# A change to a kernel

A Trainium2 kernel in raw Bass. Each change is traced through the code before it is run; then its result is given, and at the end why.

## The inputs

From the reference program:

~~~python
D_MODEL = 1024
BATCH = 1
SEQ = 512
DEPTH = 2
N_MIXERS = 2
CONV_CHANNELS = D_MODEL
CONV_WIDTH = 31
HEAD_DIM = 64
HEADS_PER_GROUP = 4
DILATION_PAIRS = ((128, 1), (512, 4), (2048, 16))
N_GROUPS = len(DILATION_PAIRS)
N_HEADS = N_GROUPS * HEADS_PER_GROUP
D_ATTN = N_HEADS * HEAD_DIM
N_BUCKETS = 32
REL_MAX_DISTANCE = 2048
D_FF = -(-8 * D_MODEL // (3 * 256)) * 256
EPS = 1e-6
N_CONV_LAYERS = (DEPTH + 1) // 2
N_ATTN_LAYERS = DEPTH // 2
NEG_INF = -1e30
DEPTH_2 = 1
RET_HEADS = 8
DSA_HEADS = 8
RET_WIDTH = RET_HEADS * HEAD_DIM
DSA_WIDTH = DSA_HEADS * HEAD_DIM
MIX_WIDTH = RET_WIDTH + DSA_WIDTH
IDX_HEADS = 8
IDX_DIM = 64
TOPK_MAX = 256
RET_CHUNK = 128
Q_BLOCK = 128
D_FF_2 = 2816
CONV_WIDTH_2 = 3
ROPE_THETA = 10000.0
IN_SIZES = (RET_WIDTH, RET_WIDTH, RET_WIDTH, RET_WIDTH,
            DSA_WIDTH, HEAD_DIM, HEAD_DIM,
            IDX_HEADS * IDX_DIM, IDX_DIM, IDX_HEADS)
_drawn_inputs = setup_inputs
def setup_inputs(seed=0):
    out = dict(first_inputs(seed))
    for name, value in second_inputs(seed + 1).items():
        if name != "x":
            out[name + "_2"] = value
    return out
def setup_inputs(seed=0):
    import zlib
    import numpy as np
    out = dict(_drawn_inputs(seed))
    spreads = {}
    factors = {'conv_b_pw1': 2.685,
     'conv_ln_b': 3.103,
     'mix_norm_post_2': 3.507,
     'ffn_norm_pre_2': 3.483,
     'ffn_norm_post_2': 5.084,
     'conv_b_2': 7.058}
    for name, (base, spread) in spreads.items():
        noise = np.random.default_rng([zlib.crc32(name.encode()), seed]).standard_normal(out[name].shape)
        drawn = base * np.exp(spread * noise) if base else spread * noise
        out[name] = __import__('jax').numpy.asarray(drawn.astype(out[name].dtype))
    for name, factor in factors.items():
        out[name] = (out[name] * factor).astype(out[name].dtype)
    return out
~~~

## The kernel

This version passes the check below. Parts that the changes do not touch are left out, as marked.

~~~python
import concourse.bass as bass
from concourse import mybir
from concourse.alu_op_type import AluOpType as ALU
from contextlib import ExitStack
F32 = mybir.dt.float32
F32R = mybir.dt.float32r
ACT = mybir.ActivationFunctionType
AX = mybir.AxisListType
P = 128
SEQ = 512
D_MODEL = 1024
DT = D_MODEL // P
CONV_WIDTH = 31
FF_TILES = 22
FF_HALF = FF_TILES // 2
# ... lines 16 to 25 left out
VECS = [("norm_mix0", 8), ("norm_mix1", 8), ("norm_ffn0", 8), ("norm_ffn1", 8), ("final", 8),
        ("b_pw1", 16), ("w_dw", CONV_WIDTH * 8), ("b_dw", 8), ("ln_g", 8), ("ln_b", 8), ("b_pw2", 8),
        ("mix_pre", 8), ("mix_post", 8), ("ffn_pre", 8), ("ffn_post", 8), ("conv3_w", 3 * 44), ("conv3_b", 44), ("masks", 8)]
# ... lines 29 to 39 left out
HD = 64
GROUP_HEADS = 4
BUCKETS = 32
NEG = -1e30
# ... lines 44 to 59 stand in the diff
        if 2 * t < GROUP_HEADS:
            jobs.append((t, [(0, 0, 128, [0]), (1, 128, 256, [0, 1])]))
            jobs.append((t, [(2, 0, 256, [1, 2]), (3, 256, 256, [2, 3])]))
        else:
# ... lines 64 to 80 left out
INP_KINDS = ["kv", "iq", "iq", "aq", "aq", "rk", "rq", "rv", "rk", "rq", "rv", "rg", "rg"]
INP_BANKS = [(2, 3), (0, 1), (6, 7)] + [(0, 1)] * 9 + [(0, 3)]
ROPE_UNITS = [j for j, k in enumerate(INP_KINDS) if k in ("iq", "rq", "rk", "aq")]
RAW_UNITS = [0] + ROPE_UNITS
SLOTS = 16
STAT_AT = SLOTS + 5
KV_AT = 2 * SLOTS + 4
# ... lines 88 to 98 left out
        self.name, self.n, self.kt, self.base = name, n, kt, base
# ... lines 100 to 102 left out
    def v(self, mult=1, add=0):
# ... lines 104 to 127 left out
def build(nc, a, out):
    layers, base = {}, 0
# ... lines 130 to 140 left out
    with ctx:
# ... lines 142 to 151 left out
        X = sb("X", [P, DT, SEQ])
# ... lines 153 to 163 left out
        R = sb("R", [P, SEQ])
        STD = sb("STD", [P, SEQ])
        ss_at = top[0]
        SSUM = sb("SSUM", [P, SEQ])
        SQ = sb("SQ", [P, 2, SEQ])
# ... lines 169 to 171 left out
        T_hid = sb("T_hid", [P, SEQ])
        FG = sb("FG", [P, DT])
# ... lines 174 to 179 left out
        PADDED = SEQ + CONV_WIDTH - 1 + 2
        U = sb("U", [P, DT, PADDED], at=arena)
        CV = sb("CV", [P, DT, SEQ], at=arena + 2 * FF_HALF * SEQ * 4)
# ... lines 183 to 199 left out
        onehot = sb("onehot", [BUCKETS + 1, 3, DIAG], at=h_at)
        table = sb("table", [BUCKETS + 1, 12], at=h_at + 4608)
        fvec = sb("fvec", [GROUP_HEADS, 3, DIAG], at=h_at + 8192)
        Y = sb("Y", [P, DT, SEQ], at=arena + 45056)
        GP = sb("GP", [P, 2, SEQ + 2], at=arena + 61440)
        AQ = sb("AQ", [P, 4, SEQ], at=arena)
        RQK = sb("RQK", [P, 8, SEQ], at=arena + 8192)
        RVT = sb("RVT", [P, 4, SEQ], at=arena + 24576)
        IQ = sb("IQ", [P, 4, SEQ], at=arena + 32768)
        OA = sb("OA", [P, 4, SEQ], at=arena + 32768)
        E2 = sb("E2", [P, 2, SEQ], at=arena + 40960)
        CS = sb("CS", [P, 2, SEQ], at=arena + 45056)
# ... lines 212 to 216 left out
        ISC = sb("ISC", [P, 3, SEQ], at=arena + 59392)
# ... lines 218 to 220 left out
        WK = sb("WK", [P, SEQ], at=arena + 65536)
# ... lines 222 to 225 left out
        NEGMAX = sb("NEGMAX", [P, 2, 2], at=arena + 69824)
        DEN = sb("DEN", [P, 2, 2], at=arena + 69856)
        RDEN = sb("RDEN", [P, 2, 2], at=arena + 69888)
# ... lines 229 to 235 stand in the diff
        D_lo = [sb(f"D_lo{i}", [P, CHUNK, P], F32R, at=w_at + 11264 * (3 + i) + 8192) for i in range(3)]
        tap_hi = sb("tap_hi", [P, CONV_WIDTH * DT], F32R, at=arena + 68352)
        tap_lo = sb("tap_lo", [P, CONV_WIDTH * DT], F32R, at=arena + 69344)
        T4 = [T_g, T_u, T_act, T_hid]
        LN_SQ = [SQ[:, 0, :], SQ[:, 1, :], T_u[:], T_act[:]]
        FIRST_SQ = [SSUM[:], SQ[:, 0, :], SQ[:, 1, :], T_g[:], T_u[:], T_act[:], T_hid[:], R[:]]
        bias_scratch = nc.dram_tensor("bias_scratch", (P, 12, DIAG), F32, kind="Internal").ap()
        bias_rows = nc.dram_tensor("bias_rows", (12, DIAG), F32, kind="Internal").ap()
        PS = [ctx.enter_context(nc.psum_tensor(f"PS{i}", [P, SEQ], F32)) for i in range(8)]
        AUX = PS[4:8]
        def vec(name, j, n=1):
            o = vec_at[name]
            if isinstance(j, At):
                return vecs[:, bass.ds(j.v(1, o), 1)]
            return vecs[:, o + j:o + j + 1]
        ident, ones, swap, dup, dupswap, headsum = (cmat[:, i, :] for i in range(6))
# ... lines 252 to 276 left out
        def sem(name):
            return ctx.enter_context(nc.semaphore(name))
        x_in = [sem(f"x_in{i}") for i in range(4)]
        vec_in = sem("vec_in")
# ... lines 281 to 289 left out
        acc_ready = sem("acc_ready")
        acc_free = sem("acc_free")
# ... lines 292 to 295 left out
        ss_made = sem("ss_made")
        stat_ready = sem("stat_ready")
        std_made = sem("std_made")
# ... lines 299 to 306 stand in the diff
        gate_in = sem("gate_in")
        gate_act = sem("gate_act")
        hid_made = sem("hid_made")
        hid_hi_made = sem("hid_hi_made")
        hid_lo_made = sem("hid_lo_made")
        pads_set = sem("pads_set")
        glu_made = sem("glu_made")
        conv_step = sem("conv_step")
        conv_made = sem("conv_made")
        ln_sum = sem("ln_sum")
# ... lines 317 to 419 left out
        conv_pe = sem("conv_pe")
        conv_pe_taken = sem("conv_pe_taken")
# ... lines 422 to 429 left out
        def _(sp):
# ... lines 431 to 445 left out
            def swap_halves(j):
                r = ROPE_UNITS.index(j)
                for i in range(2):
# ... lines 449 to 451 left out
                    src = T4[2 * (j % 2) + i]
# ... lines 453 to 513 left out
        def _(pe):
            def after(made, base):
                return lambda k: (made, base + k + 1)
            def product(b, kt, half, k, x_hi, x_lo, bank=None, first=0, last=None):
                dst = PS[2 * b + half if bank is None else bank]
# ... lines 519 to 549 left out
            def rms_sum(n):
# ... lines 551 to 553 left out
                nc.tensor.matmul(AUX[0][:], ones, SSUM[:], start=True, stop=True).then_inc(stat_ready, 1)
            def token_sum(n):
                pe.wait_ge(std_made, n)
                for part in range(3):
# ... lines 558 to 561 left out
                    src = (SSUM, SQ[:, 0, :], SQ[:, 1, :])[part]
# ... lines 563 to 566 left out
            def first_sum():
                pe.wait_ge(ss_made, SS_ADDS[MIX0])
                for b in range(4):
                    last = nc.tensor.matmul(AUX[0][:, b:b + 1], tokens(SSUM, b), ones[:, 0:1], start=(b == 0), stop=(b == 3))
                last.then_inc(stat_ready, 1)
            def token_spread(bank, made):
                for b in range(4):
                    last = nc.tensor.matmul(tokens(bank, b), R4[:, b:b + 1].to_broadcast([P, P]), ident, start=True, stop=True)
                last.then_inc(made, 1)
            def linear(name, x_hi=H_hi, x_lo=H_lo, ready=None, norm=None, beside_last=None):
                L = layers[name]
                def step(j):
                    first = j.i is None and j.c == 0
                    last = j.i is None and j.c == L.n - 1
                    unit(L, j, x_hi, x_lo, ready if first else None, None, beside_last if last else None)
# ... lines 582 to 585 left out
            def bias_products():
                pe.wait_ge(tab_in, 32)
                pe.wait_ge(pads_set, 2)
                pe.wait_ge(const2_in, 16)
                pe.wait_ge(acc_free, layers["pw2"].base)
                for g in range(3):
                    nc.tensor.matmul(PS[1 + g][0:GROUP_HEADS, 0:DIAG], table[:, GROUP_HEADS * g:GROUP_HEADS * (g + 1)],
                                     onehot[:, g, :], start=True, stop=True).then_inc(fvec_ps, 1)
            def conv_tap(n):
                m, t = PE_TAPS[n]
                p = [x for x, _ in PE_TILES].index(m)
                c, x = n // CHUNK, n % CHUNK
                if n == 0:
                    pe.wait_ge(std_made, 1)
# ... lines 600 to 612 stand in the diff
                    pe.wait_ge(first_lo, 1)
                if k == DT // 2:
                    pe.wait_ge(w_lo, 1)
                pe.wait_ge(h_lo_made, k + 1)
                for half in range(2):
                    last = product(0, L.kt, half, k, H_hi, H_lo)
                    if k == L.kt - 1:
                        last.then_inc(acc_ready, 1)
            for j in range(1, L.n):
                pe.wait_ge(w_lo, j + 1)
                if j >= 2:
                    pe.wait_ge(acc_free, j - 1)
                for half in range(2):
                    for k in range(L.kt):
                        last = product(j % 2, L.kt, half, k, H_hi, H_lo)
                        if k == L.kt - 1:
                            last.then_inc(acc_ready, 1)
                        g = SLOTS * j + 8 * half + k
                        if g == SUM0_AT:
                            first_sum()
# ... lines 633 to 646 stand in the diff
                if m == LN_PAIR:
                    pe.wait_ge(xc_made, DT + 1)
                else:
                    pe.wait_ge(xc_sq, m + 1)
                nc.tensor.matmul(PS[1][:], ones, LN_SQ[m % 4], start=(n == 0), stop=(n == len(LN_SUMS) - 1)).then_inc(ln_var_ready, 1)
            linear("pw2", HID_hi, HID_lo, ready=after(ln_lo_made, 0))
            def three_units(L):
                pe.wait_ge(w_lo, L.base + 2)
                pe.wait_ge(acc_free, L.base)
                for k in range(L.kt + 1):
                    if k < L.kt:
                        pe.wait_ge(h_lo_made, H_BASE[FFN_PRE] + k + 1)
                        for half in range(2):
                            last = product(L.base % 2, L.kt, half, k, H_hi, H_lo)
                            if k == L.kt - 1:
                                last.then_inc(acc_ready, 1)
                    if k:
                        last = product(1 - L.base % 2, L.kt, 0, k - 1, H_hi, H_lo)
                        if k == L.kt:
                            last.then_inc(acc_ready, 1)
                for k in range(L.kt):
                    last = product(1 - L.base % 2, L.kt, 1, k, H_hi, H_lo)
                    if k == L.kt - 1:
                        last.then_inc(acc_ready, 1)
                    if k == 3:
                        pe.wait_ge(ss_made, SS_BASE[FFN_PRE] + SS_ADDS[FFN_PRE])
                        pe.wait_ge(std_made, FFN_PRE)
                        for b in range(4):
                            tok = nc.tensor.matmul(AUX[0][:, b:b + 1], tokens(SSUM, b), ones[:, 0:1], start=(b == 0), stop=(b == 3))
                        tok.then_inc(stat_ready, 1)
                pe.wait_ge(w_lo, L.base + 3)
                for half in range(2):
                    for k in range(L.kt):
                        last = product(L.base % 2, L.kt, half, k, H_hi, H_lo, 6 + half)
                        if k == L.kt - 1:
                            last.then_inc(acc_ready, 1)
# ... lines 683 to 735 left out
            def dilated_values(n):
# ... lines 737 to 742 left out
                for x, (blk, c, key) in enumerate(ch):
                    first = x == 0 or ch[x - 1][0] != blk
                    end = x + 1 == len(ch) or ch[x + 1][0] != blk
# ... lines 746 to 867 left out
            def rv_transposes(n):
# ... lines 869 to 871 left out
                src = T4[(2 if n < 2 else 0) + n % 2]
# ... lines 873 to 982 left out
        def _(act):
# ... lines 984 to 992 left out
            def h_hi(n, gain, m):
# ... lines 994 to 997 left out
                dst = H_hi[:, bass.ds(m.v(), 1), :].rearrange("p o n -> p (o n)")
                src = X[:, bass.ds(m.v(), 1), :].rearrange("p o n -> p (o n)")
                scale = vec(gain, m) if gain is not None else FG[:, bass.ds(m.v(), 1)]
                nc.scalar.activation(dst, src, ACT.Copy, scale=scale).then_inc(h_hi_made, 1)
            def square(n, m, src=None):
                if src is None:
                    src = X[:, bass.ds(m.v(), 1), :].rearrange("p o n -> p (o n)")
# ... lines 1005 to 1012 left out
                dst = SSUM[:] if first else SQ[:, m.parity, :]
                nc.scalar.activation(dst, src, ACT.Square).then_inc(sq_made, 1)
                if n == FINAL:
                    dst = SSUM2[:] if first else SQ2[:, m.parity, :]
                    if m.i is not None or m.c >= 3:
                        act.wait_ge(ssum2, m.v(1, -2))
                    nc.scalar.activation(dst, src, ACT.Square, scale=vec("final", m)).then_inc(ssum2_sq, 1)
            def token_std(n):
                act.wait_ge(stat_ready, n + 1)
                nc.scalar.activation(STD4[:], AUX[0][:, 0:4], ACT.Sqrt, bias=epst[:], scale=1.0 / D_MODEL).then_inc(std_made, 1)
            def std(n):
                act.wait_ge(stat_ready, n + 1)
                nc.scalar.activation(STD[:], AUX[0][:], ACT.Sqrt, bias=epst[:], scale=1.0 / D_MODEL).then_inc(std_made, 1)
# ... lines 1026 to 1029 left out
            nc.scalar.activation(W_hi[0][:, 0:FIRST_COLS], W_raw[0][:, 0:FIRST_COLS], ACT.Copy).then_inc(w_half, 1)
            for m in range(0, DT, 2):
                if m == 2:
                    act.wait_ge(raw_in[0], 16)
                    nc.scalar.activation(W_hi[0][:, FIRST_COLS:2 * FIRST_COLS], W_raw[0][:, FIRST_COLS:2 * FIRST_COLS],
                                         ACT.Copy).then_inc(w_hi, 1)
# ... lines 1036 to 1042 left out
            first_square(DT - 2)
            first_square(DT - 1)
            act.wait_ge(vec_in, 16)
            act.dma_start(cmat[:, 2:9, :], a["cmat"][:, 2:9, :]).then_inc(const2_in, 16)
# ... lines 1047 to 1056 stand in the diff
                if p >= 2:
                    act.wait_ge(conv_pe, PE_ENDS[p - 2])
                n = SEQ + CONV_WIDTH - 1
                nc.scalar.activation(UP_hi[:, p % 2, 0:n], U[:, m, 0:n], ACT.Copy).then_inc(u_hi, 1)
            def diagonals(c):
                if c == 0:
                    act.wait_ge(w_parts, 2)
                if c >= 3:
                    act.wait_ge(conv_pe, CHUNK * (c - 2))
                for x, (m, t) in enumerate(PE_TAPS[CHUNK * c:CHUNK * (c + 1)]):
                    for dst, tap in ((D_hi, tap_hi), (D_lo, tap_lo)):
                        w = tap[:, t * DT + m:t * DT + m + 1].bitcast(F32)
                        last = nc.scalar.activation(dst[c % 3][:, x, :], ident, ACT.Copy, scale=w)
                last.then_inc(diag_made, 1)
            def glu_gate(j):
                act.wait_ge(gate_in, j + 1)
                nc.scalar.activation(T_act[:], T_g[:], ACT.Sigmoid, bias=vec("b_pw1", At(DT + j))).then_inc(gate_act, 1)
            def beside_pw1(g):
                j, s = divmod(g, SLOTS)
                if s == 0:
                    if j == 1:
                        token_std(MIX0)
                        warm_table(ACT.Sigmoid)
                        act.wait_ge(r_ps, TOKEN_NORMS.index(MIX0) + 1)
                        nc.scalar.activation(R[:], AUX[1][:], ACT.Copy).then_inc(r_copied, 1)
                        split_hi(act, L, At(0))
# ... lines 1083 to 1106 stand in the diff
            act.wait_ge(fvec_made, 3)
            act.dma_start(bias_rows.rearrange("(g h) d -> h g d", h=GROUP_HEADS), fvec[:]).then_inc(rows_out, 16)
            warm_table(ACT.Sqrt)
            for m in range(DT):
# ... lines 1111 to 1113 left out
                nc.scalar.activation(LN_SQ[m % 4], CV[:, m, :], ACT.Square).then_inc(xc_sq, 1)
            act.wait_ge(ln_var_ready, len(LN_SUMS))
            nc.scalar.activation(STD[:], PS[1][:], ACT.Sqrt, bias=epst[:], scale=1.0 / D_MODEL).then_inc(ln_std, 1)
            warm_table(ACT.Silu)
            for m in range(DT):
                act.wait_ge(ln_scaled, m + 1)
                nc.scalar.activation(CV[:, m, :], CV[:, m, :], ACT.Silu, bias=vec("ln_b", m), scale=vec("ln_g", m)).then_inc(ln_act, 1)
                act.wait_ge(ln_act, m + 1)
                nc.scalar.activation(HID_hi[:, m, :], CV[:, m, :], ACT.Copy).then_inc(ln_hi_made, 1)
# ... lines 1123 to 1165 left out
            def hid_hi(j, q0):
                act.wait_ge(hid_made, j.v(1, q0 + 1))
                dst = HID_hi[:, bass.ds(j.v(), 1), :].rearrange("p o n -> p (o n)")
# ... lines 1169 to 1175 left out
            def load_bias():
                act.wait_ge(scr_out, 16)
                t = bias_scratch.tensor
                def diagonals(h, rows, n):
                    return bass.AP(t, h * DIAG + rows - 1, [[12 * DIAG - 1, rows], [DIAG, GROUP_HEADS], [1, n]])
# ... lines 1181 to 1241 left out
            def raw_copy(j, half):
                i = RAW_UNITS.index(j)
                act.wait_ge(acc_ready, 2 * (L.base + j) + half + 1)
                if j == 0:
                    dst = A2[half]
                else:
                    dst = T4[2 * (j % 2) + half]
# ... lines 1249 to 1252 left out
                nc.scalar.activation(dst[:], PS[INP_BANKS[j][half]][:], ACT.Copy,
                                     scale=-HD ** -0.5 if INP_KINDS[j] == "aq" else 1.0).then_inc(raw_made, 1)
            def index_relu(p):
# ... lines 1256 to 1267 left out
                for n in (2 * p, 2 * p + 1):
                    h = n % 8
                    act.wait_ge(idx_rel, n + 1)
                    dst = buf[n % 4] if h else ISC[:, b - 1, 0:w]
                    nc.scalar.activation(dst, buf[n % 4], ACT.Copy, scale=IW[:, b, h:h + 1]).then_inc(idx_w, 1)
            def dsa_exp(n):
                w = P * (DSA_JOBS[n][0] + 1)
                act.wait_ge(a_nm, 2 * n + 2)
                for i in range(2):
                    if n:
                        act.wait_ge(a_pt_ps, 2 * n - 1 + i)
                    nc.scalar.activation(E2[:, i, 0:w], PS[2 + i][:, 0:w], ACT.Exp, scale=-1.0,
                                         bias=NEGMAX[:, n % 2, i:i + 1], accum_out=DEN[:, n % 2, i:i + 1]).then_inc(a_e, 1)
# ... lines 1281 to 1355 left out
            def mixed_hi(k):
                if k < 4:
                    act.wait_ge(gated, k + 1)
                    nc.scalar.activation(H_hi[:, k, :], RQK[:, k, :], ACT.Copy).then_inc(m_hi_made, 1)
                else:
                    act.wait_ge(acc_ready, 2 * (L.base + L.n))
                    act.wait_ge(oa_made, 16)
                    nc.scalar.activation(H_hi[:, k, :], OA[:, k - 4, :], ACT.Copy).then_inc(a_hi_made, 1)
# ... lines 1364 to 1376 left out
            def conv_gate_steps(name, j0, norm=None):
                L, q0 = layers[name], gu_base[name]
                def step(j):
                    if norm is None or j.i is not None or j.c != 1:
                        split_hi(act, L, j)
                    if j.i is None and j.c == 0 and norm is not None:
                        token_std(norm)
                        split_hi(act, L, At(1))
                        act.wait_ge(r_ps, TOKEN_NORMS.index(norm) + 1)
                        nc.scalar.activation(R[:], AUX[1][:], ACT.Copy).then_inc(r_copied, 1)
                    q = q0 - 44
                    for i, y in enumerate((T_g, T_u)):
                        act.wait_ge(g3_in, j.v(2, 2 * q + 1 + i))
                        nc.scalar.activation(y[:], GP[:, i, 2:SEQ + 2], ACT.Identity, scale=vec("conv3_w", j.plus(88 + 22 * i + j0)),
                                             bias=vec("conv3_b", j.plus(22 * i + j0))).then_inc(c3_y, 1)
# ... lines 1392 to 1396 left out
            add_steps("dn2a")
            conv_gate_steps("gu2b", 11)
            y_squares("dn2b", FFN_POST)
# ... lines 1400 to 1406 stand in the diff
                if m >= DT - POOL_LAST:
                    act.wait_ge(x_pool, m - DT + POOL_LAST + 1)
                else:
# ... lines 1410 to 1412 left out
        def _(pool):
            nc.gpsimd.memset(epst[:], EPS).then_inc(eps_set, 1)
            nc.gpsimd.memset(eps2t[:], EPS * EPS).then_inc(eps_set, 1)
            nc.gpsimd.memset(U[:, :, 0:CONV_WIDTH - 1], 0.0).then_inc(pads_set, 1)
            pool.wait_ge(pads_set, 1)
            def add_square(n, m):
# ... lines 1419 to 1423 left out
                nc.gpsimd.tensor_tensor(SSUM[:], SSUM[:], SQ[:, m.parity, :], ALU.add).then_inc(ss_made, 1)
                if n == FINAL:
                    pool.wait_ge(ssum2_sq, m.v(1, 1))
                    if m.i is not None or m.c >= 2:
                        pool.wait_ge(ssum2, m.v(1, -1))
# ... lines 1429 to 1447 stand in the diff
            add_squares(FFN0)
            add_squares(MIX1)
            pool.wait_ge(std_made, MIX1 + 1)
            nc.gpsimd.memset(B2[:], NEG).then_inc(pads_set, 1)
# ... lines 1452 to 1454 left out
            def rope(j):
                r = ROPE_UNITS.index(j)
                dst = {"iq": IQ, "rq": RQK, "rk": RQK, "aq": AQ}[INP_KINDS[j]]
# ... lines 1458 to 1460 left out
                for i in range(2):
# ... lines 1462 to 1465 left out
                    nc.gpsimd.tensor_tensor(dst[:, m0 + i, :], dst[:, m0 + i, :], TS[i][:], ALU.add).then_inc(rope_made, 1)
            def kv_rotated():
                pool.wait_ge(cr_made, 2)
                for i, dst in enumerate((KK, II)):
                    pool.wait_ge(kv_in[i], 96)
                    nc.gpsimd.tensor_tensor(dst[:], dst[:], CS[:, 0, :], ALU.mult).then_inc(kv_rot, 1)
                    nc.gpsimd.tensor_tensor(TSK[:, i, :], TSK[:, i, :], CS[:, 1, :], ALU.mult).then_inc(kv_rot, 1)
                    pool.wait_ge(kv_rot, 2 * i + 2)
                    nc.gpsimd.tensor_tensor(dst[:], dst[:], TSK[:, i, :], ALU.add).then_inc(kv_made, 1)
            def index_sum(b):
                w = P * (b + 1)
                buf = (SQ[:, 0, 0:w], SQ[:, 1, 0:w], DEC[:, 0, 0:w], DEC[:, 1, 0:w])
                for h in range(1, 8):
# ... lines 1479 to 1481 left out
                    nc.gpsimd.tensor_tensor(ISC[:, b - 1, 0:w], ISC[:, b - 1, 0:w], buf[n % 4], ALU.add).then_inc(isc_made, 1)
# ... lines 1483 to 1493 left out
                add_square(FFN_PRE, At(m))
            nc.gpsimd.memset(GP[:, :, 0:2], 0.0).then_inc(pads_set, 1)
            add_squares(FFN_POST)
# ... lines 1497 to 1505 stand in the diff
            dve.wait_ge(gain_in, 16)
            def h_lo(n, gain, m):
                dve.wait_ge(h_hi_made, m.v(1, H_BASE[n] + 1))
                dst = H_lo[:, bass.ds(m.v(), 1), :].rearrange("p o n -> p (o n)")
                hi = H_hi[:, bass.ds(m.v(), 1), :].rearrange("p o n -> p (o n)").bitcast(F32)
                src = X[:, bass.ds(m.v(), 1), :].rearrange("p o n -> p (o n)")
                scale = vec(gain, m) if gain is not None else FG[:, bass.ds(m.v(), 1)]
                nc.vector.scalar_tensor_tensor(out=dst, in0=src, scalar=scale, in1=hi, op0=ALU.mult,
                                               op1=ALU.subtract).then_inc(h_lo_made, 1)
            def rms(n):
                dve.wait_ge(std_made, n + 1)
                nc.vector.reciprocal(R[:], STD[:]).then_inc(r_made, 1)
                dve.wait_ge(r_made, n + 1)
            def split_lo(L, j):
                u = j.plus(L.base + 2)
# ... lines 1521 to 1532 left out
            def first_add(m):
# ... lines 1534 to 1536 left out
                nc.vector.tensor_tensor(SSUM[:], SSUM[:], FIRST_SQ[m], ALU.add).then_inc(ss_made, 1)
# ... lines 1538 to 1547 left out
            first_add(5)
            lo_of(At(1), kts[1])
            first_add(6)
            first_add(7)
# ... lines 1552 to 1591 stand in the diff
                n = SEQ + CONV_WIDTH - 1
                nc.vector.tensor_tensor(UP_lo[:, p % 2, 0:n], U[:, m, 0:n], UP_hi[:, p % 2, 0:n].bitcast(F32),
                                        ALU.subtract).then_inc(u_lo, 1)
            dve.wait_ge(w_parts, 1)
            nc.vector.tensor_tensor(tap_lo[:], vecs[:, vec_at["w_dw"]:vec_at["w_dw"] + CONV_WIDTH * DT],
# ... lines 1597 to 1599 left out
            dve.wait_ge(pads_set, 1)
            for j in range(L.n):
                u = At(L.base + j)
                if j == 0:
                    dve.wait_ge(std_made, MIX0 + 1)
                    nc.vector.reciprocal(R4[:], STD4[:]).then_inc(r_made, 1)
                    dve.wait_ge(r_copied, COPIED_NORMS.index(MIX0) + 1)
                dve.wait_ge(acc_ready, u.v(2, 2))
# ... lines 1608 to 1610 left out
                nc.vector.tensor_tensor(T_g[:], PS[2 * b + 1][:], R[:], ALU.mult).then_inc(gate_in, 1)
                if j:
                    dve.wait_ge(glu_made, j)
                nc.vector.tensor_tensor(T_u[:], PS[2 * b][:], R[:], ALU.mult).then_inc(acc_free, 1)
                dve.wait_ge(gate_act, j + 1)
                dve.wait_ge(acc_free, j + 1)
                nc.vector.scalar_tensor_tensor(out=U[:, j, HALO:HALO + SEQ], in0=T_u[:], scalar=vec("b_pw1", j),
                                               in1=T_act[:], op0=ALU.add, op1=ALU.mult).then_inc(glu_made, 1)
                if j < L.n - 1:
                    if j:
# ... lines 1621 to 1638 stand in the diff
                                               op0=ALU.mult, op1=ALU.add).then_inc(xc_made, 1)
            dve.wait_ge(xc_sq, LN_PAIR + 2)
            nc.vector.tensor_tensor(LN_SQ[LN_PAIR % 4], LN_SQ[LN_PAIR % 4], LN_SQ[LN_PAIR % 4 + 1], ALU.add).then_inc(xc_made, 1)
            split_lo(L, At(L.n - 1))
            dve.wait_ge(ln_std, 1)
            nc.vector.reciprocal(T_g[:], STD[:]).then_inc(ln_r, 1)
            dve.wait_ge(ln_r, 1)
            def ln_scale(m):
                nc.vector.tensor_tensor(CV[:, m, :], CV[:, m, :], T_g[:], ALU.mult).then_inc(ln_scaled, 1)
            for m in range(3):
                ln_scale(m)
            for m in range(DT):
# ... lines 1651 to 1653 left out
                nc.vector.tensor_tensor(HID_lo[:, m, :], CV[:, m, :], HID_hi[:, m, :].bitcast(F32),
                                        ALU.subtract).then_inc(ln_lo_made, 1)
            def add_steps(name, x0, norm=None, gain=None, bias=None):
                L = layers[name]
                def step(j):
                    u = j.plus(L.base)
                    b = u.parity
                    for half in range(2):
                        m = At(2 * j.c + half, None if j.i is None else j.i * 2)
                        dve.wait_ge(acc_ready, u.v(2, half + 1))
                        x = X[:, bass.ds(m.v(), 1), :].rearrange("p o n -> p (o n)")
                        if bias is None:
                            i = nc.vector.tensor_tensor(x, x, PS[2 * b + half][:], ALU.add)
                        else:
                            i = nc.vector.scalar_tensor_tensor(out=x, in0=PS[2 * b + half][:], scalar=vec(bias, m),
# ... lines 1669 to 1674 left out
                    nc.vector.sem_inc(acc_free, 1)
# ... lines 1676 to 1720 left out
            def logits(n):
# ... lines 1722 to 1728 left out
                for i in range(2):
# ... lines 1730 to 1736 left out
                    else:
                        w = SEQ // nb
                        bias = (B0, B1, B2)[g][:, h % GROUP_HEADS:h % GROUP_HEADS + 1, :].to_broadcast([P, nb, w])
# ... lines 1740 to 1843 left out
            def taken(j, half):
                dve.wait_ge(acc_ready, 2 * (L.base + j) + half + 1)
                kind, bank = INP_KINDS[j], PS[INP_BANKS[j][half]]
                if kind == "kv":
                    dve.wait_ge(kv_in[half], 96)
                    dst, scale = A2[half][:], R
                elif j in ROPE_UNITS:
                    dve.wait_ge(raw_made, 2 * RAW_UNITS.index(j) + half + 1)
                    m = 4 * (kind == "rk") + 2 * (kind in INP_KINDS[:j]) + half
                    dst, scale = {"iq": IQ, "rq": RQK, "rk": RQK, "aq": AQ}[kind][:, m, :], CS[:, 0, :]
                else:
# ... lines 1855 to 1858 left out
                    dst, scale = T4[2 * (j % 2) + half][:], R
# ... lines 1860 to 1893 left out
            def index_mask(b):
                dve.wait_ge(isc_made, 7 * b)
                dst = ISC[:, b - 1, b * P:(b + 1) * P]
                nc.vector.scalar_tensor_tensor(out=dst, in0=later, scalar=-3.0e38, in1=dst, op0=ALU.mult,
                                               op1=ALU.add).then_inc(isc_mask, 1)
            def choose(n):
                b, i = 1 + n // 16, n % 16
                w = P * (b + 1)
                src = ISC[:, b - 1, 0:w] if i == 0 else WK[:, 0:w]
# ... lines 1903 to 1981 left out
            def mixed_lo(k):
                if k < 4:
                    dve.wait_ge(m_hi_made, k + 1)
                    src, made = RQK[:, k, :], m_lo_made
                else:
                    dve.wait_ge(a_hi_made, k - 3)
                    src, made = OA[:, k - 4, :], a_lo_made
# ... lines 1989 to 2168 left out
    at = {"q": 0, "k": 768, "v": 1536}
# ... lines 2170 to 2204 left out
~~~

## The check

Each version is built for the chip and then run in the instruction-level simulator with its race detector on. The run must end, and the outputs must be finite and agree with the reference within bounds. A version can fail by a data race, a semaphore race, a deadlock, NaN or inf, wrong values, a read of memory that it has not written, or a refusal by the build. The simulator fills memory that was never written with NaN and refuses most reads of bytes that still belong to an earlier tile.

## Change 1, to the kernel above

~~~diff
--- before.py
+++ after.py
@@ -44,16 +44,23 @@
 DIAG = 384
 TOPK = 128
 RET_HEADS = 8
-PE_TILES = [(1, 0), (3, 0), (5, 6), (7, 10)]
+PE_TILES = [(1, 0), (5, 22), (7, 5)]
 PE_TAPS = [(m, t) for m, t0 in PE_TILES for t in range(t0, CONV_WIDTH)]
 PE_ENDS = [n + 1 for n, (m, t) in enumerate(PE_TAPS) if t == CONV_WIDTH - 1]
-DVE_TILES = [(0, 31), (2, 31), (4, 31), (5, 6), (6, 31), (7, 10)]
-DVE_TAPS = [5, 8, 21, 24, 24, 24, 24]
+DVE_TILES = [0, 3, 4, 6]
+DVE_TAPS = [5, 8, 9, 16, 16, 16, 16]
+POOL_TILES = [(2, CONV_WIDTH), (5, 22), (7, 5)]
+POOL_TAPS = [(m, t) for m, end in POOL_TILES for t in range(end)]
+POOL_ENDS = [n + 1 for n, (m, t) in enumerate(POOL_TAPS) if (m, t + 1) in POOL_TILES]
+SCALED = [n for n, (m, t) in enumerate(POOL_TAPS) if t]
 CHUNK = 6
 CHUNKS = (len(PE_TAPS) + CHUNK - 1) // CHUNK
-FIRST_TAP = 48
-CHUNK_AT = {g: c for c, g in enumerate([33, 36, 39] + [FIRST_TAP + CHUNK * (c - 2) for c in range(3, CHUNKS)])}
-TAKE_AT = {FIRST_TAP + PE_ENDS[i] + 1: i for i in range(2)}
+FIRST_TAP, TAPS_INSIDE = 64, 32
+CHUNK_AT = {g: c for c, g in enumerate([40, 46, 52] + [FIRST_TAP + 2 * CHUNK * (c - 2) for c in range(3, 8)])}
+TAKE_AT = FIRST_TAP + 2 * PE_ENDS[0] + 1
+SCALED_AT = [50 + 3 * k // 2 for k in range(30)] + [101 + 3 * k // 2 for k in range(18)]
+MEAN_POOL = [0, 2, 3, 1, 4]
+MADE = [0, 3, 4, 5, 6, 7]
 def dilated_jobs():
     jobs = []
     for t in range(6):
@@ -229,7 +236,7 @@
         A2 = [sb(f"A2{i}", [P, SEQ], at=w_at + 11264 * i + 8192) for i in range(2)]
         RF = sb("RF", [P, SEQ], at=w_at + 11264 * 4 + 8192)
         TS = [sb(f"TS{i}", [P, SEQ], at=w_at + 11264 * (2 + i) + 8192) for i in range(2)]
-        CVacc = T_hid
+        TAP = [SQ[:, 0, :], SQ[:, 1, :], STD[:], T_hid[:]]
         UP_hi = sb("UP_hi", [P, 2, PADDED], F32R, at=arena + 17408)
         UP_lo = sb("UP_lo", [P, 2, PADDED], F32R, at=arena + 21760)
         D_hi = [sb(f"D_hi{i}", [P, CHUNK, P], F32R, at=w_at + 11264 * i + 8192) for i in range(3)]
@@ -299,8 +306,8 @@
         r_made = sem("r_made")
         r_ps = sem("r_ps")
         r_copied = sem("r_copied")
-        y_scaled = sem("y_scaled")
-        t_pool = sem("t_pool")
+        act_scaled = sem("act_scaled")
+        pool_tap = sem("pool_tap")
         x_pool = sem("x_pool")
         warmed = sem("warmed")
         w_half = sem("w_half")
@@ -600,13 +607,15 @@
                 if n in (0, *PE_ENDS):
                     pe.wait_ge(u_lo, p + 1)
                     pe.wait_ge(r_copied, COPIED_NORMS.index(MIX0) + 1)
+                    if p == 2:
+                        pe.wait_ge(conv_pe_taken, 1)
                 if x == 0:
                     pe.wait_ge(diag_made, c + 1)
                 d_hi, d_lo = D_hi[c % 3][:, x, :], D_lo[c % 3][:, x, :]
                 x_hi, x_lo = UP_hi[:, p % 2, t:t + SEQ], UP_lo[:, p % 2, t:t + SEQ]
-                nc.tensor.matmul(AUX[p][:], d_hi, x_hi, start=n in (0, *PE_ENDS), stop=False)
-                nc.tensor.matmul(AUX[p][:], d_hi, x_lo, start=False, stop=False)
-                nc.tensor.matmul(AUX[p][:], d_lo, x_hi, start=False, stop=t == CONV_WIDTH - 1).then_inc(conv_pe, 1)
+                nc.tensor.matmul(AUX[p % 2][:], d_hi, x_hi, start=n in (0, *PE_ENDS), stop=False)
+                nc.tensor.matmul(AUX[p % 2][:], d_hi, x_lo, start=False, stop=False)
+                nc.tensor.matmul(AUX[p % 2][:], d_lo, x_hi, start=False, stop=t == CONV_WIDTH - 1).then_inc(conv_pe, 1)
             L = layers["pw1"]
             for k in range(L.kt):
                 if k == 0:
@@ -633,14 +642,20 @@
                         if g == SPREAD0_AT:
                             pe.wait_ge(r_made, MIX0 + 1)
                             token_spread(AUX[1], r_ps)
-                        if g >= FIRST_TAP:
-                            conv_tap(g - FIRST_TAP)
-            for n in range(SLOTS * L.n - FIRST_TAP, len(PE_TAPS)):
+                        if g >= FIRST_TAP and g % 2 == 0:
+                            conv_tap((g - FIRST_TAP) // 2)
+            for n in range(TAPS_INSIDE, len(PE_TAPS)):
                 conv_tap(n)
-            bias_products()
-            pe.wait_ge(ln_sum, 7)
+                if n == 55:
+                    bias_products()
+            pe.wait_ge(acc_free, L.n)
+            pe.wait_ge(ln_sum, len(MEAN_POOL) - 1)
             nc.tensor.matmul(PS[0][:], ones, SSUM[:], start=True, stop=False)
-            pe.wait_ge(conv_made, 6)
+            pe.wait_ge(conv_made, MADE.index(5) + 1)
+            nc.tensor.matmul(PS[0][:], ones, CV[:, 5, :], start=False, stop=False)
+            pe.wait_ge(conv_made, MADE.index(6) + 1)
+            nc.tensor.matmul(PS[0][:], ones, CV[:, 6, :], start=False, stop=False)
+            pe.wait_ge(conv_made, MADE.index(7) + 1)
             nc.tensor.matmul(PS[0][:], ones, CV[:, 7, :], start=False, stop=True).then_inc(ln_sum_ready, 1)
             pe.wait_ge(fvec_made, 3)
             for n, m in enumerate(LN_SUMS):
@@ -1047,10 +1062,19 @@
             nc.scalar.activation(tap_hi[:], vecs[:, vec_at["w_dw"]:vec_at["w_dw"] + CONV_WIDTH * DT], ACT.Copy).then_inc(w_parts, 1)
             L = layers["pw1"]
             act.wait_ge(eps_set, 2)
-            def take_conv(p):
-                act.wait_ge(conv_pe, PE_ENDS[p])
-                m = PE_TILES[p][0]
-                nc.scalar.activation(CV[:, m, :], AUX[p][:], ACT.Identity, bias=vec("b_dw", m)).then_inc(conv_pe_taken, 1)
+            def take_conv():
+                act.wait_ge(conv_pe, PE_ENDS[0])
+                m = PE_TILES[0][0]
+                nc.scalar.activation(CV[:, m, :], AUX[0][:], ACT.Identity, bias=vec("b_dw", m)).then_inc(conv_pe_taken, 1)
+            def scaled_tap(k):
+                n = SCALED[k]
+                m, t = POOL_TAPS[n]
+                if t == 1:
+                    act.wait_ge(glu_made, m + 1)
+                if k >= len(TAP):
+                    act.wait_ge(pool_tap, SCALED[k - len(TAP)] + 1)
+                nc.scalar.activation(TAP[k % len(TAP)], U[:, m, t:t + SEQ], ACT.Copy,
+                                     scale=vec("w_dw", t * DT + m)).then_inc(act_scaled, 1)
             def conv_hi(p):
                 m = PE_TILES[p][0]
                 act.wait_ge(glu_made, m + 1)
@@ -1083,24 +1107,30 @@
                     glu_gate(j - 1)
                     if j > 1:
                         split_hi(act, L, At(j - 1))
-                    if j - 1 in (1, 3, 5):
-                        conv_hi((j - 2) // 2)
+                    if j - 1 in (1, 5):
+                        conv_hi((j - 1) // 4)
                 if g in CHUNK_AT:
                     diagonals(CHUNK_AT[g])
-                if g in TAKE_AT:
-                    take_conv(TAKE_AT[g])
+                if g == TAKE_AT:
+                    take_conv()
+                if g in SCALED_AT:
+                    scaled_tap(SCALED_AT.index(g))
             def take_bias(g):
                 act.wait_ge(fvec_ps, g + 1)
                 nc.scalar.activation(fvec[:, g, :], PS[1 + g][0:GROUP_HEADS, 0:DIAG], ACT.Copy).then_inc(fvec_made, 1)
             for g in range(SLOTS, SLOTS * L.n):
                 beside_pw1(g)
             glu_gate(L.n - 1)
-            conv_hi(3)
+            conv_hi(2)
             act.dma_start(onehot[:], a["onehot"]).then_inc(tab_in, 16)
             act.dma_start(table[0:BUCKETS, :], a["rel_bias"]).then_inc(tab_in, 16)
-            for g, c in CHUNK_AT.items():
-                if g >= SLOTS * L.n:
-                    diagonals(c)
+            for k in range(len(SCALED_AT), len(SCALED) - 4):
+                scaled_tap(k)
+            diagonals(8)
+            for k in range(len(SCALED) - 4, len(SCALED)):
+                scaled_tap(k)
+            diagonals(9)
+            diagonals(10)
             split_hi(act, L, At(L.n - 1))
             for g in range(3):
                 take_bias(g)
@@ -1400,7 +1430,7 @@
             token_std(FFN_POST)
             for m in range(DT - POOL_LAST, DT):
                 act.wait_ge(sq_made, 8 * FFN_POST + m + 1)
-                nc.scalar.activation(Y[:, m, :], Y[:, m, :], ACT.Copy, scale=vec("ffn_post", m)).then_inc(y_scaled, 1)
+                nc.scalar.activation(Y[:, m, :], Y[:, m, :], ACT.Copy, scale=vec("ffn_post", m)).then_inc(act_scaled, 1)
             act.wait_ge(r_ps, len(TOKEN_NORMS) + 1)
             nc.scalar.activation(R[:], AUX[2][:], ACT.Copy).then_inc(r_copied, 1)
             for m in (1, 5, 3, 7):
@@ -1429,19 +1459,40 @@
                     nc.gpsimd.tensor_tensor(SSUM2[:], SSUM2[:], SQ2[:, m.parity, :], ALU.add).then_inc(ssum2, 1)
             L = layers["pw1"]
             pool.wait_ge(stat_ready, 1)
-            for n, (m, made, count) in enumerate([(0, conv_made, 1), (1, conv_pe_taken, 1), (2, conv_made, 2), (3, conv_pe_taken, 2),
-                                                  (4, conv_made, 3), (6, conv_made, 4), (5, conv_made, 5)]):
-                if m == 6:
-                    pool.wait_ge(ln_sum, n)
-                    pool.wait_ge(acc_ready, 2 * (L.base + L.n))
-                    nc.gpsimd.memset(table[BUCKETS:BUCKETS + 1, :], NEG).then_inc(pads_set, 1)
-                    pool.wait_ge(pads_set, 2)
-                pool.wait_ge(made, count)
-                if n == 0:
-                    nc.gpsimd.tensor_copy(SSUM[:], CV[:, m, :]).then_inc(ln_sum, 1)
+            def taps(x):
+                m, end = POOL_TILES[x]
+                for n in range(POOL_ENDS[x] - end, POOL_ENDS[x]):
+                    t = POOL_TAPS[n][1]
+                    if t == 0:
+                        pool.wait_ge(vec_in, 16)
+                        pool.wait_ge(glu_made, m + 1)
+                        nc.gpsimd.tensor_scalar(CV[:, m, :], U[:, m, 0:SEQ], vec("w_dw", m), vec("b_dw", m),
+                                                ALU.mult, ALU.add).then_inc(pool_tap, 1)
+                        continue
+                    k = SCALED.index(n)
+                    pool.wait_ge(act_scaled, k + 1)
+                    pool.wait_ge(pool_tap, n)
+                    nc.gpsimd.tensor_tensor(CV[:, m, :], CV[:, m, :], TAP[k % len(TAP)], ALU.add).then_inc(pool_tap, 1)
+            def mean_add(i):
+                m = MEAN_POOL[i]
+                if m == 1:
+                    pool.wait_ge(conv_pe_taken, 1)
                 else:
-                    pool.wait_ge(ln_sum, n)
-                    nc.gpsimd.tensor_tensor(SSUM[:], SSUM[:], CV[:, m, :], ALU.add).then_inc(ln_sum, 1)
+                    pool.wait_ge(conv_made, MADE.index(m) + 1)
+                pool.wait_ge(ln_sum, i - 1)
+                nc.gpsimd.tensor_tensor(SSUM[:], SSUM[:], CV[:, m, :], ALU.add).then_inc(ln_sum, 1)
+            taps(0)
+            pool.wait_ge(conv_made, 1)
+            pool.wait_ge(pool_tap, POOL_ENDS[0])
+            nc.gpsimd.tensor_tensor(SSUM[:], CV[:, 0, :], CV[:, 2, :], ALU.add).then_inc(ln_sum, 1)
+            mean_add(2)
+            taps(1)
+            mean_add(3)
+            mean_add(4)
+            pool.wait_ge(acc_ready, 2 * (L.base + L.n))
+            nc.gpsimd.memset(table[BUCKETS:BUCKETS + 1, :], NEG).then_inc(pads_set, 1)
+            pool.wait_ge(pads_set, 2)
+            taps(2)
             def add_squares(norm):
                 for m in range(DT):
                     add_square(norm, At(m))
@@ -1497,9 +1548,9 @@
             pool.wait_ge(r_copied, COPIED_NORMS.index(FFN_POST) + 1)
             for n in range(POOL_LAST):
                 m = DT - POOL_LAST + n
-                pool.wait_ge(y_scaled, n + 1)
-                nc.gpsimd.tensor_tensor(Y[:, m, :], Y[:, m, :], R[:], ALU.mult).then_inc(t_pool, 1)
-                pool.wait_ge(t_pool, n + 1)
+                pool.wait_ge(act_scaled, len(SCALED) + n + 1)
+                nc.gpsimd.tensor_tensor(Y[:, m, :], Y[:, m, :], R[:], ALU.mult).then_inc(pool_tap, 1)
+                pool.wait_ge(pool_tap, len(POOL_TAPS) + n + 1)
                 nc.gpsimd.tensor_tensor(X[:, m, :], X[:, m, :], Y[:, m, :], ALU.add).then_inc(x_pool, 1)
         @block.vector
         def _(dve):
@@ -1552,40 +1603,35 @@
             dve.wait_ge(vec_in, 16)
             L = layers["pw1"]
             HALO = CONV_WIDTH - 1
-            todo = [(m, t) for m, end in DVE_TILES for t in range(end)]
+            todo = [(m, t) for m in DVE_TILES for t in range(CONV_WIDTH)]
             taken_steps = [0]
             def conv(count, upto):
                 while count and todo and todo[0][0] < upto:
                     m, t = todo.pop(0)
-                    dst = (CV[:, m, :], CVacc[:])[t % 2]
+                    acc = AUX[2 + t % 2][:]
                     w = vec("w_dw", t * DT + m)
                     src = U[:, m, t:t + SEQ]
                     if t >= 2:
                         dve.wait_ge(conv_step, taken_steps[0] - 1)
                     if t == 0:
-                        i = nc.vector.tensor_scalar(dst, src, w, vec("b_dw", m), ALU.mult, ALU.add)
+                        i = nc.vector.tensor_scalar(acc, src, w, vec("b_dw", m), ALU.mult, ALU.add)
                     elif t == 1:
-                        i = nc.vector.tensor_scalar(dst, src, w, None, ALU.mult)
+                        i = nc.vector.tensor_scalar(acc, src, w, None, ALU.mult)
                     else:
-                        i = nc.vector.scalar_tensor_tensor(out=dst, in0=src, scalar=w, in1=dst, op0=ALU.mult, op1=ALU.add)
+                        dst = CV[:, m, :] if t == CONV_WIDTH - 1 else acc
+                        i = nc.vector.scalar_tensor_tensor(out=dst, in0=src, scalar=w, in1=acc, op0=ALU.mult, op1=ALU.add)
                     i.then_inc(conv_step, 1)
                     taken_steps[0] += 1
                     count -= 1
-                    if (m, t + 1) in DVE_TILES:
+                    if t == CONV_WIDTH - 1:
                         dve.wait_ge(conv_step, taken_steps[0])
-                        i = nc.vector.tensor_tensor(CV[:, m, :], CV[:, m, :], CVacc[:], ALU.add)
-                        if t == CONV_WIDTH - 1:
-                            i.then_inc(conv_made, 1)
-                            dve.wait_ge(conv_made, (0, 2, 4, 6).index(m) + 1)
-                        else:
-                            i.then_inc(conv_step, 1)
-                            taken_steps[0] += 1
-                            dve.wait_ge(conv_step, taken_steps[0])
-            def conv_joined(p):
+                        nc.vector.tensor_tensor(CV[:, m, :], CV[:, m, :], AUX[3][:], ALU.add).then_inc(conv_made, 1)
+                        dve.wait_ge(conv_made, MADE.index(m) + 1)
+            def conv_join(p):
                 m = PE_TILES[p][0]
                 dve.wait_ge(conv_pe, PE_ENDS[p])
-                nc.vector.tensor_tensor(CV[:, m, :], CV[:, m, :], AUX[p][:], ALU.add).then_inc(conv_made, 1)
-                dve.wait_ge(conv_made, 3 + p)
+                dve.wait_ge(pool_tap, POOL_ENDS[p])
+                nc.vector.tensor_tensor(CV[:, m, :], CV[:, m, :], AUX[p % 2][:], ALU.add).then_inc(conv_made, 1)
             def conv_lo(p):
                 m = PE_TILES[p][0]
                 dve.wait_ge(u_hi, p + 1)
@@ -1621,18 +1667,18 @@
                         dve.wait_ge(glu_made, j + 1)
                         conv(4, j + 1)
                     split_lo(L, At(j))
-                    if j in (1, 3, 5):
-                        conv_lo(j // 2)
+                    if j in (1, 5):
+                        conv_lo(j // 4)
                     if j == 0:
                         dve.wait_ge(glu_made, 1)
                     conv(DVE_TAPS[j] - (4 if j else 0), j + 1)
             dve.wait_ge(glu_made, L.n)
             conv(1, DT)
-            conv_lo(3)
-            conv(9, DT)
-            conv_joined(2)
+            conv_lo(2)
+            conv(20, DT)
+            conv_join(1)
             conv(len(todo), DT)
-            conv_joined(3)
+            conv_join(2)
             dve.wait_ge(ln_sum_ready, 1)
             for m in range(DT):
                 nc.vector.scalar_tensor_tensor(out=CV[:, m, :], in0=PS[0][:], scalar=-1.0 / D_MODEL, in1=CV[:, m, :],
~~~

### Trace

1. Hunks in order.
- Constants: TensorE takes tile 1 whole, taps 22–30 of tile 5 and 5–30 of tile 7; GpSimd takes tile 2 and the heads of 5 and 7; VectorE takes 0, 3, 4, 6.
- `CVacc` goes; `TAP` = SQ0, SQ1, STD, T_hid.
- `y_scaled`, `t_pool` become `act_scaled`, `pool_tap`.
- `conv_tap` writes `AUX[p % 2]`, with a `conv_pe_taken` wait.
- Taps on even slots; `bias_products` moves to n == 55; the mean takes four matmuls.
- ScalarE: one `take_conv`, new `scaled_tap`, new tail order.
- GpSimd: `taps`, `mean_add`; FFN_POST offsets.
- VectorE accumulates in `AUX[2]`, `AUX[3]`; `conv_join`; new tail.

2. Counts. PE_TAPS = 31+9+26 = 66, PE_ENDS = [31, 40, 66], CHUNKS = 11. POOL_TAPS = 31+22+5 = 58, POOL_ENDS = [31, 53, 58]. SCALED has 55 entries: k 0–29 tile 2, 30–50 tile 5, 51–54 tile 7. pw1 has L.n = 8 (`conv_hi`/tile j per unit), so g ends at 127. Even g from 64 to 126 give taps 0–31, matching TAPS_INSIDE = 32. CHUNK_AT: 40, 46, 52, 76, 88, 100, 112, 124; chunks 8–10 follow in the tail. TAKE_AT = 127, inside the loop. SCALED_AT runs 50..93 and 101..126, 48 distinct values; the tail covers k 48–54. Every tap and chunk is issued once.

3. `conv_made` order on VectorE. In-loop taps total 5+8+9+64 = 86, limited by `todo[0][0] < upto`. j=0: 5; j=1: 13; j=2: 22; j=3: 38 (tile 0 done, tile 3 allowed with upto 4); j=4: 54; j=5: 70 (tile 3 done at 62, tile 4); j=6: 86. Tail: 87, then 107: tile 4 ends at 93 (count 3), tile 6 allowed. `conv_join(1)` gives 4 for tile 5, tile 6 gives 5, `conv_join(2)` gives 6. This equals MADE = [0,3,4,5,6,7].

4. VectorE operands. Each instruction has one PSUM tensor input (`in1=acc` or `AUX[3]`), fp32 writes, as the Trainium skill's page "PSUM — Partial Sum Buffer" requires. t=30 is even, reads AUX[2], writes CV; AUX[3] holds the odd taps. t≥2 waits `conv_step >= taken-1`, the step two back with the same bank. The next tile's t=0 and t=1 follow `wait_ge(conv_made, ...)`. Between `conv_join(1)` and tile 6's next tap no buffer is shared. Banks 6 and 7 have no TensorE writer in this phase now.

5. AUX[0]/AUX[1]. p=0 writes AUX[0] after `std_made >= 1`; p=1 writes AUX[1] after `r_copied`; p=2 reuses AUX[0] after `conv_pe_taken >= 1`, incremented by `take_conv`. `conv_join(p)` waits `conv_pe >= PE_ENDS[p]` and `pool_tap >= POOL_ENDS[p]` = 53, 58. Both producers are covered.

6. The TAP ring. `scaled_tap(k)` waits `pool_tap >= SCALED[k-4]+1`, the add that read that slot. k=4: SCALED[0] = 1, wait 2, the add n=1. GpSimd waits `act_scaled >= k+1` and `pool_tap >= n`. Do first writes collide with old readers? SQ was read by `first_add`, before `first_sum`, `token_std`, all earlier than g=50 on ScalarE. MIX0 uses STD4, not STD. Later: LN squares into SQ wait on xc, which follows `conv_made >= 6` and so `pool_tap >= 58`. The STD write follows `ln_var_ready`. The ring is closed at both ends.

7. U reads. `scaled_tap` waits `glu_made >= m+1` at t=1. g=50 lies in j=3; `glu_gate(2)` is issued at the start of unit 3 (under `if s == 0:`; the passing code put `diagonals` and `conv_hi` against the same placement, and `glu_gate(j - 1)` precedes these lines within a slot). Tile 5's first is k=30 at g=101, j=6, five slots in. Tile 7's first is k=51, after `glu_gate(L.n - 1)`. The pad columns: GpSimd has `wait_ge(pads_set, 1)`; ScalarE inherits it through `glu_made`, as VectorE waits `pads_set >= 1` before.

8. Deadlock inside the loop? ScalarE k=34 (g=107) needs `pool_tap >= 33`: GpSimd must pass `conv_made >= 1`, `mean_add(2)` (`conv_made >= 2`, tile 3, ending in VectorE iteration j=5) and tile 5's t=0. Iteration 5 needs `gate_act >= 6` and `u_hi >= 2` from `conv_hi(1)`, both issued under `if s == 0:` of unit 6. If that slot sat later than g=101, the `glu_made >= 6` wait would hang; slot 0 of unit 6 is g=96. The old chunk at g=33 needed no gate, so it does not settle it; `if s == 0:` does. TensorE tap 18 (g=100) needs chunk 3 (g=76); `diagonals(7)` at g=124 needs `conv_pe >= 30`, tap 29 at g=122, unit 7 needing `w_lo >= 8` from earlier splits. `take_conv` needs tap 30 at g=124, chunk 5 (g=100). These resolve.

9. Deadlock in the tail. GpSimd order: `taps(1)` (k≤50), `mean_add(3)` (`conv_pe_taken`), `mean_add(4)` (`conv_made >= 3`), memset, `taps(2)`. ScalarE: k 48–50, `diagonals(8)` (`conv_pe >= 36`), k 51–54, `diagonals(9)` (≥42), `diagonals(10)` (≥48). k=51..54 wait for SCALED[47..50]+1 = 50..53, all within `taps(1)`. TensorE taps 36–47 use chunks 6, 7; tap 40 needs `u_lo >= 3` from `conv_lo(2)`, needing `conv_hi(2)`, which waits `conv_pe >= 31`. Tile 4 finishes in `conv(20, DT)`, before `conv_join(1)`. `bias_products` at n=55 needs `tab_in` 32, `pads_set >= 2` and `acc_free >= 8`, none depending on taps past 55. `take_bias` follows `diagonals(10)`. No cycle.

10. `table` and `onehot` sit at `h_at`, apparently over H. The memset waits `acc_ready >= 16`; the DMAs follow `glu_gate(7)` and `conv_hi(2)`, behind unit 7's products. PS[1..3] are written after `acc_free >= pw2.base`; PS[0] after `acc_free >= L.n`. D_hi/D_lo overwrite waits `conv_pe >= 6(c-2)`, the end of chunk c-3.

11. The mean. SSUM = CV0+CV2 after `stat_ready >= 1`, `conv_made >= 1`, `pool_tap >= 31`; `mean_add(2)` waits `ln_sum >= 1`, then 2, 3; total 4 = len(MEAN_POOL)-1. TensorE adds tiles 5, 6, 7 at counts 4, 5, 6. All eight tiles are summed once. `b_dw` enters once each: tile 1 in `take_conv`, GpSimd t=0 for 2, 5, 7, VectorE t=0 otherwise. The centring writes to CV wait `ln_sum_ready`, attached to the last matmul; the Trainium skill's page on TensorE states matmuls complete in program order, covering the earlier reads. CV is F32, matching `ones`.

12. UP ring: `conv_hi(2)` reuses slot 0 after `conv_pe >= 31`; `conv_lo(2)` inherits through `u_hi >= 3`. FFN_POST offsets 55 and 58 match step 2. GpSimd's `tensor_scalar` uses SBUF operands only. Left-out later waits on `ln_sum` or `conv_made` counts cannot be checked; `conv_made` still totals 6.

13. Weighing. No printed line shows a fault. The riskiest new access is the TAP ring over SQ, STD and T_hid, closed by `act.wait_ge(pool_tap, SCALED[k - len(TAP)] + 1)`, with AUX[0] reuse closed by `conv_pe_taken`. The open point is later reuse of banks 6, 7 and T_hid in omitted code. The forecast is a pass.

Verdict before the run: it passes the check (chance of passing: 66 in 100).

### Result

The version failed with a data race.

~~~text
RaceCondition: Serialization hazard (Pool instruction with Q7 core 2 writing SBUF partitions 32-47 then Pool instruction with Q7 core 0 writing SBUF partitions 32-47): the earlier instruction is Pool instruction #65 and engine Pool is only synchronized with Pool instructions through #64 when the current instruction issues; two Q7 cores both reading, or both writing, the same 16 SBUF partitions at the same time can corrupt data and hang the Pool engine (seen on trn2 hardware). Make the Pool engine wait for the earlier instruction's completion before it issues the current one.
Earlier instruction:
I-9202 :  PL TensorTensor wait:S[ln_sum]>=3 out=[dt.float32@SSUM_64_set:[[512, 128], [1, 512]]] in=[dt.float32@SSUM_64_set:[[512, 128], [1, 512]], dt.float32@CV_77_set+2048:[[4096, 128], [1, 512]]] op=AluOpType.add  update:S[ln_sum]++1
Current instruction:
I-9204 :  PL Memset wait:S[acc_ready]>=16 out=[dt.float32@table_102_set+384:[[12, 1], [1, 12]]] mode=Const constant=4048155338  update:S[pads_set]++1
~~~

## Trying a fix

The earlier instruction, I-9202, waits for `ln_sum` >= 3 and reads `CV_77_set+2048`, which is tile 4 (4 * 512), so it is `mean_add(4)`. It covers 128 partitions, and core 2 writes 32-47. The current one, I-9204, fills `table[BUCKETS:BUCKETS + 1, :]` (+384 = 32 * 12). Cores count from the operand's start partition, 32, so core 0 serves 32-47. Between them stands only `acc_ready` >= 16, which TensorE raises. Pool knows its work through #64, not #65. The change dropped the old `pool.wait_ge(ln_sum, n)` ahead of the memset. The repair must wait for the fourth `ln_sum` increment, which `mean_add(4)` itself raises. Just before the memset is the one place needed: `pads_set` >= 2 already guards `taps(2)`, and the other added Pool operands start at partition 0.

~~~diff
--- before.py
+++ after.py
@@ -1490,4 +1490,5 @@
             mean_add(3)
             mean_add(4)
+            pool.wait_ge(ln_sum, len(MEAN_POOL) - 1)
             pool.wait_ge(acc_ready, 2 * (L.base + L.n))
             nc.gpsimd.memset(table[BUCKETS:BUCKETS + 1, :], NEG).then_inc(pads_set, 1)
~~~

The first add and `mean_add(2)`, `mean_add(3)` and `mean_add(4)` raise `ln_sum` to 4, so the new wait completes once #65 has finished and the memset's core 0 meets no running core 2. It waits only on Pool's own earlier work, so it adds no deadlock cycle. The remaining risk is a second fault hidden behind this stop, in `taps(2)`, the tail or left-out lines that reuse the ring buffers. A pass is more likely than not. Chance of passing: 77 in 100.

The patched version passed the check.

The run confirms the cause: with `pool.wait_ge(ln_sum, len(MEAN_POOL) - 1)` before the memset, the version passed; it was not run on a chip. The patch cures the fault, because the fourth add completes before the memset issues. It gives up only the overlap of that add with the memset and keeps the whole tap split. The forecast's risk of a hidden second fault did not show.

## Why change 1 failed

The rule comes from the message: two Q7 cores must not both read, or both write, the same 16 partitions at once. Here the two writes went to different tensors, `SSUM` and `table`. The Trainium skill's GPSIMD page says consecutive Pool instructions are no barrier between cores. The passing kernel waited with `pool.wait_ge(ln_sum, n)` before this memset. The message reports corruption and hangs seen on trn2, so the same fault is possible on a chip.

The trace in hindsight. Step 10 stopped short: "The memset waits `acc_ready >= 16`" is true, but the step checked the memset only against readers of H and not against the Pool instruction before it. Step 1 summarised the GpSimd hunk as "`taps`, `mean_add`", and no step listed the waits removed with the old loop. In that loop, under `if m == 6:`, `n` was 5, the count of the copy and the four adds before it, so the wait drained those Pool instructions before the one-partition write. The new code keeps the `acc_ready` and `pads_set` waits and loses that one. Step 13 therefore ranked the TAP ring as the riskiest access, and its "No printed line shows a fault" was false. Step 4 says that each VectorE instruction has one PSUM tensor input, but those at t=0 and t=1 have none; at most one is allowed, so this did no harm. The counts of steps 2, 3 and 11 recount correctly.

To carry over. When GpSimd code is reordered, count each operand's cores from its start partition. Where two Pool instructions would have different cores both read, or both write, the same 16 partitions, check that a wait or an explicit drain orders the later one after the earlier one's completion, whichever of the two is the narrow one and even for different tensors. List every wait that a rewritten block drops and find what each one ordered.
